# A change to a kernel

A Trainium2 kernel in raw Bass. Each change is traced through the code before it is run; then its result is given, and at the end why.

## The inputs

From the reference program:

~~~python
D_MODEL = 2048
BATCH = 1
SEQ = 256
DEPTH = 1
ATTN_WIDTH = D_MODEL // 2
ATTN_HEAD_DIM = 128
N_ATTN_HEADS = ATTN_WIDTH // ATTN_HEAD_DIM
SSM_WIDTH = D_MODEL - ATTN_WIDTH
SSM_HEAD_DIM = 64
N_SSM_HEADS = SSM_WIDTH // SSM_HEAD_DIM
N_SSM_GROUPS = 2
SSM_HEADS_PER_GROUP = N_SSM_HEADS // N_SSM_GROUPS
D_STATE = 128
SSM_CONV = 4
SSM_CHUNK = 256
SSM_CONV_CH = SSM_WIDTH + 2 * N_SSM_GROUPS * D_STATE
MOBA_BLOCK = 256
MOBA_TOPK = 3
MOBA_Q_CHUNK = 32
REL_BUCKETS = 32
REL_MAX_DIST = 128
FFN_DIM = 5632
FFN_CONV = 3
IN_COLS = 3 * ATTN_WIDTH + 2 * SSM_WIDTH + 2 * N_SSM_GROUPS * D_STATE + N_SSM_HEADS
EPS = 1e-6
GRID_W = 64
MEM_LEN = 256
NA_HEADS = 8
NA_HEAD_DIM = 128
NA_WIDTH = NA_HEADS * NA_HEAD_DIM
NA_ROWS_MAX = 8
NA_COLS = 16
MLA_HEADS = 8
MLA_Q_RANK = 512
MLA_KV_RANK = 256
MLA_NOPE_DIM = 128
MLA_ROPE_DIM = 64
MLA_V_DIM = 128
MLA_QK_DIM = MLA_NOPE_DIM + MLA_ROPE_DIM
MLA_WIDTH = MLA_HEADS * MLA_V_DIM
ROPE_THETA = 10000.0
Q_BLOCK = 128
X_HEADS = 4
def setup_inputs(seed=0):
    out = dict(first_inputs(seed))
    for name, value in second_inputs(seed + 1).items():
        if name != "x":
            out[name + "_2"] = value
    return out
def setup_inputs(seed=0):
    import zlib
    import numpy as np
    out = dict(_drawn_inputs(seed))
    spreads = {}
    factors = {'norm_mix_g': 2.761,
     'conv_ssm_b': 8.0,
     'd_skip': 4.111,
     'ssm_norm_g': 3.47,
     'norm_ffn_g': 3.278,
     'conv_ffn_b': 8.0,
     'ln_mix_2': 2.926,
     'q_norm_2': 8.0,
     'kv_norm_2': 4.916,
     'na_out_norm_2': 5.122,
     'mla_out_norm_2': 5.479,
     'ln_mem_2': 8.0,
     'mem_norm_2': 8.0,
     'ln_ffn_2': 5.037,
     'final_norm_2': 2.789}
    for name, (base, spread) in spreads.items():
        noise = np.random.default_rng([zlib.crc32(name.encode()), seed]).standard_normal(out[name].shape)
        drawn = base * np.exp(spread * noise) if base else spread * noise
        out[name] = __import__('jax').numpy.asarray(drawn.astype(out[name].dtype))
    for name, factor in factors.items():
        out[name] = (out[name] * factor).astype(out[name].dtype)
    return out
~~~

## The kernel

This version passes the check below. Parts that the changes do not touch are left out, as marked.

~~~python
from contextlib import ExitStack
import numpy as np
import concourse.bass as bass
from concourse import mybir
F32 = mybir.dt.float32
F32R = mybir.dt.float32r
I32 = mybir.dt.int32
ALU = mybir.AluOpType
ACT = mybir.ActivationFunctionType
AX_X = mybir.AxisListType.X
P = 128
D = 2048
S = 256
# ... lines 14 to 25 left out
REL = 512
GRID = 64
# ... lines 28 to 39 left out
G0, _g = {}, 0
for _name, _n in GROUPS:
    G0[_name] = _g
# ... lines 43 to 46 left out
ADA_AT, ADA_TURN, ADA_LAST, ADA_SEM = [], [], [], []
# ... lines 48 to 89 left out
NORM = {_n: _i + 1 for _i, _n in enumerate(["mem", "mix", "mixs", "moba", "ffn", "lnmix", "qkv", "na", "mla"])}
# ... lines 91 to 115 left out
def block_program(nc, stream, ada, xT, memT, vecs, consts, onehot, relb, rpb_dram, fin_row, out, rel_small,
                  rel_dram, k_dram, v_dram):
    ctx = ExitStack()
    with ctx:
        def sb(name, shape, dt=F32):
            return ctx.enter_context(nc.sbuf_tensor(name, shape, dt))
        def sem(name):
            return ctx.enter_context(nc.semaphore(name))
# ... lines 124 to 129 left out
        arena = sb("arena", [P, 15 * 1024])
        with nc.sbuf_tensor("work", [P, 4096], F32) as work, nc.sbuf_tensor("rstd", [P, 3 * S], F32) as rstd:
# ... lines 132 to 139 left out
        ones = sb("ones", [P, P])
        mod = sb("mod", [P, 6, 16])
        small = sb("small", [P, 64])
# ... lines 143 to 156 left out
        qx_r, kx_r = region(0, 16), region(2, 16)
# ... lines 158 to 168 left out
        ps = ctx.enter_context(nc.psum_tensor("ps", [P, 8, 512], F32))
        tab_row = stage_v[0:8, 0:REL]
        dt_row = stage_v[0:16, REL:REL + S]
        def xtok(t, lo, n):
            half, at = lo // 512, lo % 512
            return stage_v[:, lo:lo + n] if t == 0 else v_r[:, half, 512 + at:512 + at + n]
        scratch = arena[:, 14336:15360]
        row_a, row_b, row_c = rstd[:, 0:S], rstd[:, S:2 * S], rstd[:, 2 * S:3 * S]
# ... lines 177 to 180 left out
        EARLY4 = arena[:, 10240:11264]
        fin_ln = small[:, 48:64]
        fin_sq, fin_v, fin_u, fin_y = small[:, 48:56], small[:, 56:58], small[:, 58:60], small[:, 60:62]
# ... lines 184 to 187 left out
        def tok(i, t):
            return small[:, 40 + 4 * i + t:41 + 4 * i + t]
        tok_v, tok_u = small[:, 16:18], small[:, 18:20]
        TOKENS = {"na": small[:, 20:22], "mla": small[:, 22:24], "lnmem": small[:, 24:26], "lnffn": small[:, 40:42]}
# ... lines 192 to 195 left out
        def quad_turned_at(q):
            return ps[:, 4 + 2 * (q % 2):6 + 2 * (q % 2), :].rearrange("p b (c t) -> p (b c) t", t=S)
        def staging(k):
# ... lines 199 to 204 stand in the diff
            return sq[:, k % 2, 0:n * S].rearrange("p (c t) -> p c t", t=S)
        def tmp_of(k):
            return tmp[:, k % 2, :].rearrange("p (c t) -> p c t", t=S)
# ... lines 208 to 213 left out
        def early(k):
            return arena[:, 10240 + k * S:10240 + (k + 1) * S]
# ... lines 216 to 219 left out
        def stage(g):
            return arena[:, g * 1024:(g + 1) * 1024]
# ... lines 222 to 229 left out
        evac = [sem("evac0"), sem("evac1")]
# ... lines 231 to 234 left out
        fold_ready, dts_ready, zsq_ready = sem("fold_ready"), sem("dts_ready"), sem("zsq_ready")
# ... lines 236 to 242 left out
        reload_done, y_scaled = sem("reload_done"), sem("y_scaled")
# ... lines 244 to 260 left out
        r_ready, r_summed, row_ready = sem("r_ready"), sem("r_summed"), sem("row_ready")
        tok_ps, tok_ready = sem("tok_ps"), sem("tok_ready")
        last_res, last_sq = sem("last_res"), sem("last_sq")
        wa_pair, log_ready, root_ready = sem("wa_pair"), sem("log_ready"), sem("root_ready")
        fs_ready, fh_ready, fl_ready = sem("fs_ready"), sem("fh_ready"), sem("fl_ready")
        xr_ready, mod_scaled = sem("xr_ready"), sem("mod_scaled")
        taps_ready = sem("taps_ready")
# ... lines 268 to 273 stand in the diff
        def const(name, a=0, b=None):
            width = dict(CONST)[name]
# ... lines 276 to 284 left out
        def acc_tok(G):
            return ps[:, 2 * (G % 2):2 * (G % 2) + 2, :]
        def acc_b(c):
            return ps[:, 4 + 2 * c:6 + 2 * c, :].rearrange("p b (c t) -> p (b c) t", t=S)
        def ada_slot(n):
            at = ADA_AT[n] - 15360
            return arena[:, ADA_AT[n]:ADA_AT[n] + 1024] if at < 0 else work[:, 3072 + at:4096 + at]
# ... lines 292 to 305 left out
        def _(sp):
# ... lines 307 to 311 left out
            def ada_row(n):
# ... lines 313 to 320 left out
                if n == ADA_X:
                    sp.wait_ge(r_ready, NORM["mixs"])
# ... lines 323 to 391 left out
        def _(pool):
            pool.memset(ones[:, :], 1.0).then_inc(ones_ready, 1)
# ... lines 394 to 403 left out
        def _(act):
# ... lines 405 to 419 left out
            def group_done(halves):
                act.wait_ge(half_used, halves)
# ... lines 422 to 425 left out
            def square2(k, src, n=4):
                if k >= 2:
                    act.wait_ge(sq2_done, k - 1)
                act.activation(sq2(k, n), src, ACT.Square).then_inc(sq2_ready, 1)
            def res_quad(q):
                return res[:, 4 * q:4 * q + 4, :]
            def operand(name, q, at, free):
# ... lines 433 to 435 left out
                act.copy(a_hi[:, at:at + 4, :], tmp_of(k)).then_inc(ah_ready, 1)
            def load_bias(u, kind, h):
                slot = bias[:, u % 2, :]
                if kind == "moba":
                    for qt in range(2):
                        src = bass.AP(rel_dram.tensor, h * P * REL + S - 1 - P * qt, [[REL - 1, P], [1, seen(u, qt)]])
                        act.dma_start(slot[:, keys(u, qt)], src).then_inc(bias_landed[u % 2], 16)
                else:
                    act.dma_start(slot, rpb_dram[h]).then_inc(bias_landed[u % 2], 16)
            def exp_head(u):
                act.wait_ge(max_ready, u + 1)
                src = logit[:, u % 2, :] if u < 16 else ps[:, 4 + u % 2, :]
                for qt in range(2):
                    ins = act.activation(prob[:, u % 2, keys(u, qt)], src[:, keys(u, qt)],
                                         ACT.Exp, bias=small[:, 4 * (u % 2) + qt:4 * (u % 2) + qt + 1],
                                         scale=1.0 if u < 16 else 192 ** -0.5,
# ... lines 452 to 461 left out
            def head_operand(u, queries, at, gain, free):
# ... lines 463 to 466 left out
                act.activation(a_hi[:, at, :], o, ACT.Copy, scale=gain).then_inc(ah_ready, 1)
# ... lines 468 to 471 left out
            act.activation(small[:, 16:32], col("c", 0, 16), ACT.Silu).then_inc(c_ready, 1)
            memory = region(0, 16)
            def memory_pair(k):
                if k >= 4:
                    act.wait_ge(mem_low, k - 3)
                for j in range(2):
                    c = 2 * k + j
                    act.activation(mem_scaled(k)[:, j, :], memory[:, c, :], ACT.Copy, scale=col("mem_g", c))
                    ins = act.activation(a_hi[:, c, :], memory[:, c, :], ACT.Copy, scale=col("mem_g", c))
# ... lines 481 to 491 left out
            act.dma_start(con[:, :], consts).then_inc(s_const, 16)
            def spill_out(g):
# ... lines 494 to 499 stand in the diff
                t = tmp_of(k)
                for j in range(4):
                    c = 4 * q + j
                    ins = act.activation(t[:, j, :], t[:, j, :], ACT.Identity, bias=mod[:, 1, c:c + 1],
                                         scale=mod[:, 0, c:c + 1])
                ins.then_inc(tmp_ready, 1)
                operand("mix", q, 4 * q, 58 + 2 * q)
            for h in range(2, 64):
# ... lines 508 to 513 left out
                    act.wait_ge(rel_row, 1)
                    act.dma_start(rel_small, tab_row).then_inc(scr_stored, 16)
                if h in (29, 31, 33, 35):
# ... lines 517 to 533 stand in the diff
                    act.wait_ge(mod_scaled, 1)
                    mix_operand(0)
# ... lines 536 to 546 stand in the diff
            spill_out(7)
            for g in range(2):
                spill_out(g)
            hx, hb, hq = H0["xs"], H0["bz"], H0["qkv"]
            def rel_rows(j):
                dst = bass.AP(rel_dram.tensor, 2 * j * P * REL, [[REL, P], [P * REL, 2], [1, REL]])
                src = bass.AP(rel_small.tensor, 2 * j * REL, [[0, P], [REL, 2], [1, REL]])
                act.dma_start(dst, src).then_inc(scr_stored, 16)
            def first_taps(name, g, j, par):
                act.wait_ge(half_used, H0[name] + 8 * g + 8)
                for c in range(4):
                    act.activation(conv[:, par, c, :], acc(G0[name] + g)[:, c, :], ACT.Identity,
                                   scale=col("cs_w", 4 * (4 * j + c) + 3), bias=col("cs_b", 4 * j + c))\
# ... lines 560 to 563 left out
            def conv_silu(G, dst, par):
                act.wait_ge(evac[G % 2], G // 2 + 1)
                act.activation(dst, conv[:, par], ACT.Silu).then_inc(silu_ready, 1)
# ... lines 567 to 594 left out
            def qkv_out(g):
# ... lines 596 to 604 left out
                else:
                    j = g - 4
                    act.copy(v_r[:, :, 512 * j:512 * j + 512], acc_tok(G)).then_inc(evac[G % 2], 1)
# ... lines 608 to 661 left out
            act.wait_ge(r_summed, NORM["mixs"])
            rows2 = rstd[:, 0:2 * S]
            act.activation(rows2, ps[:, 6, :], ACT.Ln, scale=1.0 / 512, bias=small[:, 36:37]).then_inc(log_ready, 1)
            act.wait_ge(log_ready, 1)
            act.activation(rows2, rows2, ACT.Exp, scale=-0.5).then_inc(root_ready, 1)
# ... lines 667 to 702 left out
            act.wait_ge(r_summed, NORM["ffn"])
            act.activation(row_b, ps[:, 4, 0:S], ACT.Ln, scale=1.0 / D, bias=small[:, 36:37]).then_inc(log_ready, 1)
            act.wait_ge(log_ready, 2)
            act.activation(row_a, row_b, ACT.Exp, scale=-0.5).then_inc(root_ready, 1)
# ... lines 707 to 788 left out
            def res_turned(q):
                if q == 0:
                    act.wait_ge(tok_ready, 2)
# ... lines 792 to 833 left out
            def side(i):
# ... lines 835 to 842 left out
                if i in (14, 15):
                    j = i - 14
                    G = G0["ukv"] + 2 + j
                    group_done(H0["ukv"] + 3 + j)
                    if j == 0:
                        act.wait_ge(tok_ready, 3)
                    for t in range(2):
                        ins = act.activation(v2_r[:, t, 512 * j:512 * j + 512], acc_tok(G)[:, t, :], ACT.Copy,
                                             scale=tok(1, t))
# ... lines 852 to 871 left out
            hb2, hx = H0["wb2"], H0["xq"]
            his(hb2 + 5, 2)
# ... lines 874 to 881 stand in the diff
                residual_ready(from_)(q)
                for t in range(2):
# ... lines 884 to 912 left out
            def exp_x(u):
                act.wait_ge(max_ready, u + 1)
                for qt in range(2):
                    ins = act.activation(prob[:, u % 2, qt * S:(qt + 1) * S], ps[:, 4, qt * S:(qt + 1) * S],
                                         ACT.Exp, bias=small[:, 4 * (u % 2) + qt:4 * (u % 2) + qt + 1],
                                         scale=512 ** -0.5,
# ... lines 919 to 923 left out
            def xq_staged(x):
                if x == 0:
                    act.wait_ge(tok_ready, 4)
                stage_out(4 + x, G0["xq"] + x, hx + 8 * x + 8, lambda t: token("lnmem", t))
            def xo_high(q, src):
                act.wait_ge(half_used, hx + 26 + 2 * q)
                act.copy(a_hi[:, 4 * q:4 * q + 4, :], src).then_inc(ah_ready, 1)
# ... lines 931 to 972 left out
            def gate_silu(g, i=None):
                halves = hg + 8 * g + 8
                act.wait_ge(half_used, halves if i is None else i * 16 + halves)
                for t in range(2):
                    ins = act.activation(conv[:, g % 2, t, :], acc_tok(G0["gu"] + g)[:, t, 0:S], ACT.Silu,
                                         scale=tok(0, t))
                ins.then_inc(silu_ready, 1)
            his(hg + 12, 3)
            act.wait_ge(tok_ready, 5)
# ... lines 982 to 1001 left out
            def fin2_square(q, t):
                at = 2048 + q % 2 * 1024 + 512 * t
# ... lines 1004 to 1010 left out
            def fin2_scaled(t):
                act.wait_ge(fin_ready, t + 1)
                for q in range(2):
                    y = res_tok(q)[:, t, :]
                    act.activation(y, y, ACT.Copy, scale=fin_y[:, t:t + 1]).then_inc(out_scaled if q == 0 else out_own, 1)
# ... lines 1016 to 1028 left out
        def _(pe):
# ... lines 1030 to 1033 left out
            def half_T(h, out4, c0, first, last, chunks=4, i=None, step=0):
# ... lines 1035 to 1037 left out
                for k in range(2):
                    for f in range(chunks):
# ... lines 1040 to 1042 left out
                        pe.matmul(o, w_hi[:, h % SLOTS, w], a_lo[:, c0 + k, :], start=False, stop=False,
                                  skip_group_check=True)
# ... lines 1045 to 1130 left out
            def half_of(kind, name, n, per=8, c0=0, al=None):
                g, s = n // per, n % per
                G, h = G0[name] + g, H0[name] + n
                if s == 0:
                    pe.wait_ge(evac[G % 2], G // 2)
                if al is not None and s % 2 == 0:
                    al_quad(al + s // 2 + 1)
                if kind == "T":
                    half_T(h, acc(G), c0 + 2 * s, s == 0, s == per - 1)
                else:
                    half_N(h, acc_tok(G), c0 + 2 * s, s == 0, s == per - 1)
            def ada_sum(s, bank=7, at=0):
                pe.wait_ge(fold_ready, 2 * s + 2)
# ... lines 1144 to 1146 left out
                for r in range(4):
                    mm = pe.matmul(ps[32 * r:32 * r + 32, bank, at:at + 16], const("fold"), blocks[:, r, :],
                                   start=True, stop=True, skip_group_check=True)
                mm.then_inc(ada_summed, 1)
            def row_sums(name, *sums_):
                pe.wait_ge(r_ready, NORM[name])
                for o, parts in sums_:
                    for k, r in enumerate(parts):
                        mm = pe.matmul(o, ones[:, :], r, start=k == 0, stop=k == len(parts) - 1,
                                       skip_group_check=True)
                mm.then_inc(r_summed, 1)
            def token_sums(name, o, part_):
                pe.wait_ge(r_ready, NORM[name])
                for t in range(2):
                    mm = pe.matmul(o[:, t:t + 1], part_[:, t * P:(t + 1) * P], ones[:, 0:1], start=True, stop=True,
                                   skip_group_check=True)
                mm.then_inc(r_summed, 1)
            def transposed(src, o):
                for t in range(2):
# ... lines 1166 to 1172 stand in the diff
                    pe.matmul(ps[0:8, 1, 0:S], tab_rel, tab_hot[:, 0:S],
# ... lines 1174 to 1187 stand in the diff
                if n == 62:
                    ada_sum(1)
# ... lines 1190 to 1196 stand in the diff
            G, h = G0["dt"], H0["dt"]
            pe.wait_ge(evac[G % 2], G // 2)
            wait_half(h)
            wait_half(h + 1)
            o = acc_tok(G)[0:16, 0, 0:S]
            for k in range(16):
                w = slice(k * 16, (k + 1) * 16)
                pe.matmul(o, w_hi[:, h % 4, w], a_hi[:, k, :], start=k == 0, stop=False, skip_group_check=True)
                pe.matmul(o, w_hi[:, h % 4, w], a_lo[:, k, :], start=False, stop=False, skip_group_check=True)
                mm = pe.matmul(o, w_lo[:, h % SLOTS, w], a_hi[:, k, :], start=False, stop=k == 15,
                               skip_group_check=True)
            mm.then_inc(half_used, 2)
            def turn_steps():
                pe.wait_ge(dt_copied, 1)
                for t in range(2):
                    mm = pe.transpose(acc_tok(G0["dt"])[:, 1, 16 * t:16 * t + 16], dt_row[:, t * P:(t + 1) * P],
                                      ident[0:16, 0:16])
                mm.then_inc(dt_turned, 1)
            for n in range(24):
# ... lines 1216 to 1219 left out
                half_of("T", "bz", n)
# ... lines 1221 to 1231 left out
            pe.wait_ge(fold_ready, 7)
# ... lines 1233 to 1241 left out
            for g in range(2):
                pe.matmul(ps[:, 4 + g, 0:S], bc_r[:, g, 0:P], bc_r[:, 2 + g, :], start=True, stop=True,
                          skip_group_check=True)
                pe.matmul(ps[:, 4 + g, S:S + P], bc_r[:, g, P:S], bc_r[:, 2 + g, P:S], start=True,
                          stop=True, skip_group_check=True).then_inc(gram_ready, 1)
            def segment(h):
# ... lines 1248 to 1255 left out
                for k, r in enumerate((seg_hi, seg_lo)):
                    mm = pe.matmul(o[:, P:S], ones_r[:, :], r[:, h % 2, S:S + P], start=False, stop=k == 1,
                                   skip_group_check=True)
# ... lines 1259 to 1285 left out
            def scores(u):
# ... lines 1287 to 1289 left out
                if u == 1:
                    pe.wait_ge(fold_ready, ADA_X // 16)
# ... lines 1292 to 1295 left out
                for qt in range(2):
                    o = ps[:, 4 + u % 2, keys(u, qt)]
                    a = slice(qt * P, (qt + 1) * P)
                    if u < 16:
                        mm = pe.matmul(o, q_r[:, h, a], k_r[:, h, 0:seen(u, qt)], start=True, stop=True,
                                       skip_group_check=True)
                    else:
                        pe.matmul(o, qn_r[:, h, a], kn_r[:, h, :], start=True, stop=False, skip_group_check=True)
                        mm = pe.matmul(o, ckv_r[:, h // 2, a], ckv_r[:, 6 + h % 2, :], start=False, stop=True,
                                       skip_group_check=True)
# ... lines 1306 to 1309 left out
            def turn(u):
# ... lines 1311 to 1314 left out
                if u < 8:
                    for kt, qt in ((0, 0), (0, 1), (1, 1)):
                        at = keys(u, qt).start + kt * P
# ... lines 1318 to 1364 left out
            for p in range(2):
                for s in range(4):
# ... lines 1367 to 1369 left out
                    for k in range(2):
                        for f in range(2 * p, 2 * p + 2):
                            w = slice(k * 512 + f * P, k * 512 + (f + 1) * P)
                            o, c = acc(G)[:, f, :], 2 * s + k
                            pe.matmul(o, w_hi[:, h % SLOTS, w], a_hi[:, c, :], start=c == 0 and f % 2 == 0, stop=False,
                                      skip_group_check=True)
# ... lines 1376 to 1384 left out
            pe.wait_ge(row_ready, 2)
            pe.wait_ge(r_ready, NORM["ffn"])
# ... lines 1387 to 1396 left out
            mm.then_inc(r_summed, 1)
# ... lines 1398 to 1413 left out
            def down(name, hs0):
# ... lines 1415 to 1437 left out
                def last_step(n):
                    pe.wait_ge(hl_ready, hs0 + n + 1)
                    for t in range(2):
                        a = slice(t * P, (t + 1) * P)
                        for s in range(4):
# ... lines 1443 to 1446 left out
                            for k in range(2):
                                w = slice(k * 512, k * 512 + 512)
                                pe.matmul(o, a_hi[:, c0 + k, a], w_hi[:, h % SLOTS, w], start=False, stop=False,
                                          skip_group_check=True)
                                pe.matmul(o, a_lo[:, c0 + k, a], w_hi[:, h % SLOTS, w], start=False, stop=False,
                                          skip_group_check=True)
# ... lines 1453 to 1499 left out
            def rotate(G, chunks):
                pe.wait_ge(evac[G % 2], G // 2)
                for j, c in enumerate(chunks):
                    mm = pe.matmul(acc(G)[:, j, :], const("rot"), ckv_r[:, c, :], start=True, stop=True,
                                   skip_group_check=True)
# ... lines 1505 to 1512 left out
            pe.wait_ge(row_ready, 3)
# ... lines 1514 to 1529 left out
            pe.matmul(ps[:, 5, 0:S], const("rot"), ckv_r[:, 6, :], start=True, stop=True,
                      skip_group_check=True).then_inc(rot_ready, 1)
# ... lines 1532 to 1537 left out
            pe.wait_ge(row_ready, 4)
# ... lines 1539 to 1580 left out
            pe.wait_ge(tok_ready, 3)
            scores(8)
            for u in range(8, 24):
# ... lines 1584 to 1589 left out
                if u == 18:
                    pe.wait_ge(row_ready, 5)
# ... lines 1592 to 1602 left out
            def xq_half(n):
                half_of("N", "xq", n, al=al_before("lnmem") if n < 8 else None)
            def xo_half(n):
# ... lines 1606 to 1609 left out
                if g == 0 and s % 2 == 0:
                    al_quad(al_before("xo") + s // 2 + 1)
                half_N(H0["xo"] + n, acc_tok(G), 2 * s, s == 0, s == 7)
# ... lines 1613 to 1618 stand in the diff
                        mm = pe.matmul(ps[:, 4, qt * S:(qt + 1) * S], qx_r[:, 4 * x + c, qt * P:(qt + 1) * P],
                                       kx_r[:, 4 * x + c, :], start=c == 0, stop=c == 3, skip_group_check=True)
                mm.then_inc(s_ready, 1)
# ... lines 1622 to 1629 left out
            def values_x(u):
# ... lines 1631 to 1636 left out
                for c in range(4):
                    for kt in range(2):
                        w = slice((4 * x + c) * P, (4 * x + c + 1) * P)
                        mm = pe.matmul(x_out()[:, c, :], vx_r[:, kt, w], probT[:, u % 2, kt * S:(kt + 1) * S],
                                       start=kt == 0, stop=kt == 1, skip_group_check=True)
# ... lines 1642 to 1648 stand in the diff
                if n % 8 == 7 and n < 32:
                    turn_x(24 + n // 8)
                if n % 8 == 1 and n > 8:
# ... lines 1652 to 1658 left out
            for n in range(16):
                half_of("N", "gu", n, al=al_before("lnffn") if n < 8 else None)
            groups("N", "gu", 2, 22)
            down("down2", 22)
        @block.vector
        def _(dve):
# ... lines 1665 to 1672 left out
            def ada_narrow(n):
# ... lines 1674 to 1697 left out
                at = 32 * (hs % 2) + 16 * u
# ... lines 1699 to 1703 left out
                else:
                    ins.then_inc(fold_ready, 1)
                    dve.wait_ge(fold_ready, hs + 1)
            def ada_row(n):
# ... lines 1708 to 1711 left out
                if k == 0 and hs >= 2:
                    dve.wait_ge(fold_ready, hs - 1 if n < NARROW else hs)
# ... lines 1714 to 1727 left out
            def fold_half(hs, sums):
                s, p = hs // 2, hs % 2
                at = 13312 if hs >= 10 else 12288 if hs == 8 else 11264
                t = arena[:, at:at + 1024]
                dve.wait_ge(fold_ready, hs) if hs else None
# ... lines 1733 to 1736 left out
                dve.tensor_reduce(folded[:, s % 2, 32 * p:32 * p + 32], t.rearrange("p (b i) -> p b i", i=32), AX_X,
                                  ALU.add).then_inc(fold_ready, 1)
# ... lines 1739 to 1743 left out
            def ada_mod(s, bank=7, at=0):
                dve.wait_ge(ada_summed, s + 1)
                sl = ADA_ORDER[s]
                dve.tensor_tensor(mod[:, s, :], ps[:, bank, at:at + 16], col("b_ada", 16 * sl, 16), ALU.add)\
                   .then_inc(mod_ready, 1)
                dve.wait_ge(mod_ready, s + 1)
                if sl in (1, 4):
                    g = col("mix_g" if sl == 1 else "ffn_g", 0, 16)
                    dve.scalar_tensor_tensor(out=mod[:, s, :], in0=mod[:, s, :], scalar=1.0, in1=g,
                                             op0=ALU.add, op1=ALU.mult).then_inc(mod_scaled, 1)
                    dve.wait_ge(mod_scaled, 1 if sl == 1 else 2)
            def root(v, u, y):
                link(dve.tensor_scalar(u.bitcast(I32), v.bitcast(I32), 1, None, ALU.logical_shift_right))
                settle()
                link(dve.tensor_scalar(y.bitcast(I32), u.bitcast(I32), -1.0, float(0x5F3759DF), ALU.mult,
                                       ALU.add))
                settle()
                for _ in range(3):
                    link(dve.scalar_tensor_tensor(out=u, in0=v, scalar=-0.5, in1=y, op0=ALU.mult,
                                                  op1=ALU.mult))
                    settle()
                    link(dve.tensor_tensor(u, u, y, ALU.mult))
                    settle()
                    link(dve.scalar_tensor_tensor(out=y, in0=u, scalar=1.5, in1=y, op0=ALU.add,
                                                  op1=ALU.mult))
                    settle()
            def means(name, *sums_):
                dve.wait_ge(r_summed, NORM[name])
# ... lines 1772 to 1774 left out
            def add_up(k, dst, n=4):
                dve.wait_ge(sq2_ready, k + 1)
                dve.tensor_reduce(dst, sq2(k, n).rearrange("p c t -> p t c"), AX_X, ALU.add).then_inc(sq2_done, 1)
            def joined(k, first, dst):
                dve.wait_ge(sq2_done, k + 1)
                dve.tensor_reduce(dst, first.rearrange("p (c t) -> p t c", t=S), AX_X, ALU.add).then_inc(r_ready, 1)
            def parts_ready(k):
                dve.wait_ge(sq2_done, k + 1)
                dve.engine_nop().then_inc(r_ready, 1)
            def low(name, q, at, src):
                dve.wait_ge(ah_ready, al_before(name) + q + 1)
                dve.tensor_tensor(a_lo[:, at:at + 4, :], src, a_hi[:, at:at + 4, :].bitcast(F32),
                                  ALU.subtract).then_inc(al_ready, 1)
            def low_of_ring(name, q, at):
                low(name, q, at, tmp_of(tmp_before(name) + q))
            def res_quad(q):
                return res[:, 4 * q:4 * q + 4, :]
            def token_scaled(name, q, n):
                if q >= 2:
# ... lines 1794 to 1801 stand in the diff
                        ins = dve.transpose(y[:, :, :, 32 * a:32 * a + 32], x[:, :, :, 32 * b:32 * b + 32])
                return ins
            def stage_turned(k, G, dst):
                dve.wait_ge(evac[G % 2], G // 2 + 1)
                turned(staging(k), dst).then_inc(staged_turned, 1)
            def quad_in(name, q):
                if q >= 2:
                    dve.wait_ge(al_ready, al_before(name) + q - 1)
                turned(res_tok(q), quad_turned_at(q)).then_inc(quad_turned, 1)
# ... lines 1811 to 1817 left out
            def out_residual(q, G, halves, name=None):
                dve.wait_ge(half_used, halves)
                for t in range(2):
                    y = res_tok(q)[:, t, :]
                    ins = dve.scalar_tensor_tensor(out=y, in0=acc_tok(G)[:, t, :], scalar=token(name, t) if name else 1.0,
# ... lines 1823 to 1825 left out
            def token_norm(name, n):
# ... lines 1827 to 1833 left out
                dve.engine_nop().then_inc(tok_ready, 1)
            def out_rows(dst, G, row, halves, n=4):
                dve.wait_ge(half_used, halves)
                dve.tensor_tensor(dst, acc(G)[:, 0:n, :], over_chunks(row, n), ALU.mult).then_inc(evac[G % 2], 1)
            def tok_copy(at, n, src, width=2):
                dve.wait_ge(tok_ps, n)
                dve.tensor_copy(small[:, at:at + width],
                                ps[:, 7, src:src + width * P].rearrange("p (t n) -> p t n", n=P)[:, :, 0])\
                   .then_inc(tok_ready, 1)
            def front(u):
                dve.wait_ge(s_ready, u + 1)
                src = ps[:, 4 + u % 2, :]
                neg = small[:, 4 * (u % 2):4 * (u % 2) + 2]
                lo = keys(u, 0).start
                if u < 16:
# ... lines 1849 to 1856 left out
                    src = logit[:, u % 2, :]
# ... lines 1858 to 1881 left out
            def heads_sum(n, src, dst):
                dve.wait_ge(hsq_ready, n)
                dve.tensor_reduce(dst, src.rearrange("p c t -> p t c"), AX_X, ALU.add).then_inc(r_ready, 1)
# ... lines 1885 to 1912 left out
            def convolve(dst, src, w, b, taps, signal, extra=None, first=None):
# ... lines 1914 to 1917 left out
                for shift in range(1, taps):
                    if first is None or shift > 1:
                        settle(extra)
                    for c in range(4):
                        if first is not None and shift == 1:
                            dve.wait_ge(tap_ready, first + c // 2 * 2 + 2)
                        ins = dve.scalar_tensor_tensor(out=dst[:, c, shift:S], in0=src[:, c, 0:S - shift],
                                                       scalar=w(c, taps - 1 - shift),
                                                       in1=dst[:, c, shift:S], op0=ALU.mult, op1=ALU.add)
# ... lines 1927 to 1935 left out
            dve.engine_nop().then_inc(evac[G % 2], 1)
            link(dve.memset(tab_row[:, S:REL], MASKED))
            dve.memset(small[:, 36:37], EPS)
# ... lines 1939 to 1946 left out
            add_up(0, early(0))
            add_up(1, early(1))
# ... lines 1949 to 1951 left out
            dve.tensor_copy(tab_row[:, 0:S], ps[0:8, 1, 0:S]).then_inc(rel_row, 1)
            add_up(2, early(2))
# ... lines 1954 to 1974 stand in the diff
                    if q == 3:
                        joined(7, EARLY4, row_b)
                if h == 40:
                    boundary(0)
                if h == 43:
                    means("mix", (ps[:, 6, 0:S], D))
                    root(ps[:, 6, 0:S], ps[:, 6, S:2 * S], row_a)
                if h == 62:
                    boundary(1)
                ada_rows(rows_by(h))
                if h in (45, 48):
                    q = (45, 48).index(h)
# ... lines 1987 to 2004 left out
            dve.tensor_copy(dt_row, acc_tok(G)[0:16, 0, 0:S]).then_inc(dt_copied, 1)
# ... lines 2006 to 2020 left out
            dve.wait_ge(fold_ready, 6)
# ... lines 2022 to 2090 left out
            dve.engine_nop().then_inc(r_ready, 1)
# ... lines 2092 to 2142 left out
            dve.engine_nop().then_inc(row_ready, 1)
# ... lines 2144 to 2172 left out
            dve.engine_nop().then_inc(evac[G % 2], 1)
            dve.wait_ge(r_summed, NORM["ffn"])
            dve.engine_nop().then_inc(sq2_done, 1)
# ... lines 2176 to 2238 left out
            dve.wait_ge(fold_ready, 10)
# ... lines 2240 to 2299 left out
            root(v1, u1, row_c)
            link(dve.scalar_tensor_tensor(out=v2, in0=v2, scalar=1.0 / D, in1=row_c, op0=ALU.mult, op1=ALU.mult))
            settle()
            link(dve.tensor_tensor(v2, v2, row_c, ALU.mult))
            settle()
            link(dve.tensor_scalar(v2, v2, EPS, None, ALU.add))
            settle()
            root(v2, u2, row_b)
            dve.tensor_tensor(row_a, row_b, row_c, ALU.mult).then_inc(row_ready, 1)
# ... lines 2309 to 2315 stand in the diff
            add_up(K0["qkv"] + 1, part(1), n=2)
            parts_ready(21)
            def win2_out(dst, g):
                stage_turned(g - 2, win2_group(g), dst)
# ... lines 2320 to 2337 left out
            def turned_in_banks(n, G, chunks):
# ... lines 2339 to 2345 left out
                dve.engine_nop().then_inc(rot_done, 1)
            turned_key()
            win2_out(q_r[:, 4:8, :], 3)
            means("qkv", (ps[:, 6, 0:S], 512), (ps[:, 6, S:2 * S], 256))
            root(ps[:, 6, :], ps[:, 5, :], rstd[:, S:3 * S])
# ... lines 2351 to 2357 stand in the diff
                for t in range(2):
                    ins = dve.tensor_scalar(dst[:, t, :], acc_tok(G)[:, t, :], tok(i, t), None, ALU.mult)
# ... lines 2360 to 2364 left out
            def side(i):
# ... lines 2366 to 2370 left out
                if i == 9:
                    out_rows(qn_r[:, 0:4, :], G0["uq"] + 1, row_b, hq2 + 4)
                if i == 10:
                    out_rows(qn_r[:, 4:8, :], G0["uq"] + 2, row_b, hq2 + 6)
                if i == 11:
                    turned_in_banks(2, G0["rot"], 4)
                if i == 13:
                    out_rows(kn_r[:, 4:8, :], G0["ukv"] + 1, row_c, hk2 + 2)
                if i in (20, 22, 26, 30):
                    mix_out("wa2", (20, 22, 26, 30).index(i), "na")
# ... lines 2381 to 2386 left out
            for u in range(8, 24):
# ... lines 2388 to 2404 left out
                if u == 17:
                    dve.wait_ge(r_summed, NORM["na"])
                    dve.tensor_scalar(tok_v, ps[:, 6, S:S + 2], 1.0 / 1024, EPS, ALU.mult, ALU.add).then_inc(row_ready, 1)
                    dve.wait_ge(row_ready, 5)
                    root(tok_v, tok_u, TOKENS["na"])
            late_low(23)
            heads_sum(24, qn_r, part(0))
            dve.wait_ge(r_summed, NORM["mla"])
# ... lines 2413 to 2415 left out
            root(v, u, TOKENS["mla"])
# ... lines 2417 to 2422 left out
                    turned_low("lnmem", q - 1)
            turned_low("lnmem", 3)
# ... lines 2425 to 2433 stand in the diff
                    xo_low(2, x_out())
                dve.wait_ge(s_ready, u + 1)
                neg = small[:, 4 * (u % 2):4 * (u % 2) + 2]
                link(dve.tensor_reduce(neg, ps[:, 4, :].rearrange("p (q k) -> p q k", q=2), AX_X, ALU.max,
                                       negate=True))
# ... lines 2439 to 2444 stand in the diff
            ho = H0["xo"]
            def xo_out(q):
# ... lines 2447 to 2461 left out
            def gated(g):
                G, base = G0["gu"] + g, 25 + g + 1
                dve.wait_ge(silu_ready, base)
                dve.tensor_tensor(conv[:, g % 2, 2:4, :], acc_tok(G)[:, :, S:2 * S], conv[:, g % 2, 0:2, :], ALU.mult)                   .then_inc(evac[G % 2], 1)
# ... lines 2466 to 2492 left out
            def last_out(q, t):
                dve.wait_ge(tok_done, 2 * t + q - 1)
                token_residual(q, t, acc_tok(G0["down2"] + q)).then_inc(last_y, 1)
# ... lines 2496 to 2556 left out
    after = (p[:, None] > p[None, :]).astype(np.float32)
# ... lines 2558 to 2576 left out
def _near(rpb):
# ... lines 2578 to 2582 left out
    row, at = np.broadcast_arrays(7 + r - 2 * qt - q // GRID, np.clip(15 - c + k, 0, 30))
# ... lines 2584 to 2624 left out
    turned = lambda x: x[0].T.reshape(16, P, S).transpose(1, 0, 2)
# ... lines 2626 to 2644 left out
~~~

## The check

Each version is built for the chip and then run in the instruction-level simulator with its race detector on. The run must end, and the outputs must be finite and agree with the reference within bounds. A version can fail by a data race, a semaphore race, a deadlock, NaN or inf, wrong values, a read of memory that it has not written, or a refusal by the build. The simulator fills memory that was never written with NaN and refuses most reads of bytes that still belong to an earlier tile.

## Change 1, to the kernel above

~~~diff
--- before.py
+++ after.py
@@ -199,6 +199,9 @@
             at = k % 2 * 1024
             s = arena[:, 12288 + at:13312 + at] if k < 4 else work[:, at:at + 1024]
             return s.rearrange("p (t n) -> p t n", t=2)
+        def key_stage(g):
+            at = 12288 + g * 1024 if g < 2 else g * 1024
+            return arena[:, at:at + 1024].rearrange("p (t n) -> p t n", t=2)
         def over_chunks(row, n):
             return row.unsqueeze(1).broadcast_to([P, n, S])
         def sq2(k, n=4):
@@ -268,6 +271,7 @@
         fg_ready, hsq_ready = sem("fg_ready"), sem("hsq_ready")
         staged_turned = sem("staged_turned")
         ckv_high, ckv_low = sem("ckv_high"), sem("ckv_low")
+        keys_landed, keys_turned = sem("keys_landed"), sem("keys_turned")
         tsq_ready, quad_turned = sem("tsq_ready"), sem("quad_turned")
         def col(name, i=0, n=1):
             return vec[:, V0[name] + i:V0[name] + i + n]
@@ -494,6 +498,13 @@
                 G = G0["xk"] + g
                 act.wait_ge(evac[G % 2], G // 2 + 1)
                 act.dma_start(k_dram[g] if g < 4 else v_dram[g - 4], stage(g)).then_inc(spill[g], 16)
+            MEMORY_OUT = (10, 18, 26, 34, 42, 50, 57)
+            def memory_out(g):
+                G = G0["xk"] + g
+                st = stage(g).rearrange("p (t n) -> p t n", t=2)
+                for t in range(2):
+                    ins = act.activation(st[:, t, :], acc_tok(G)[:, t, :], ACT.Copy, scale=tok(0, t))
+                ins.then_inc(evac[G % 2], 1)
             def mix_operand(q):
                 k = tmp_before("mix") + q
                 act.wait_ge(xr_ready, q + 1)
@@ -517,17 +528,13 @@
                     q = (29, 31, 33, 35).index(h)
                     act.wait_ge(s_res[q], 16)
                     square2(K0["mix"] + q, res_quad(q))
-                if h in (44, 50, 57):
-                    g = (44, 50, 57).index(h)
-                    group_done(40 + 8 * g)
-                    G = G0["xv"] + g
+                if h in MEMORY_OUT:
+                    g = MEMORY_OUT.index(h)
+                    group_done(8 + 8 * g)
                     if g == 0:
                         act.wait_ge(tok_ready, 1)
-                    st = stage(4 + g).rearrange("p (t n) -> p t n", t=2)
-                    for t in range(2):
-                        ins = act.activation(st[:, t, :], acc_tok(G)[:, t, :], ACT.Copy, scale=tok(0, t))
-                    ins.then_inc(evac[G % 2], 1)
-                    if g == 2:
+                    memory_out(g)
+                    if g == 6:
                         spill_out(6)
                 if h == 61:
                     act.wait_ge(mod_ready, 2)
@@ -536,11 +543,7 @@
                 if h == 62:
                     mix_operand(1)
             group_done(64)
-            G = G0["xv"] + 3
-            st = stage(7).rearrange("p (t n) -> p t n", t=2)
-            for t in range(2):
-                ins = act.activation(st[:, t, :], acc_tok(G)[:, t, :], ACT.Copy, scale=tok(0, t))
-            ins.then_inc(evac[G % 2], 1)
+            memory_out(7)
             mix_operand(2)
             his(67, 1)
             mix_operand(3)
@@ -874,8 +877,8 @@
             act.wait_ge(r_ready, NORM["mla"])
             act.wait_ge(al_ready, al_before("mla") + 8)
             for j in range(4):
-                act.dma_start(kx_r[:, 4 * j:4 * j + 4, :], k_dram[j].rearrange("p (c t) -> p c t", t=S))\
-                   .then_inc(reload_done, 16)
+                act.dma_start(key_stage(j), k_dram[j].rearrange("p (t n) -> p t n", t=2)).then_inc(keys_landed, 16)
+            for j in range(4):
                 act.dma_start(vx_r[:, :, 512 * j:512 * j + 512], v_dram[j].rearrange("p (t n) -> p t n", t=2))\
                    .then_inc(reload_done, 16)
             def squares(name, q, from_):
@@ -1166,7 +1169,6 @@
                     mm = pe.transpose(o[:, t * P:(t + 1) * P], src[:, t * P:(t + 1) * P], ident)
                 mm.then_inc(tok_ps, 1)
             ident = const("ident")
-            early4 = [early(k) for k in range(4)]
             for n in range(64):
                 if n == 2:
                     pe.wait_ge(rel_landed, 32)
@@ -1174,14 +1176,17 @@
                               start=True, stop=True).then_inc(rel_ps, 1)
                 if n == 8:
                     pe.wait_ge(ones_ready, 1)
-                    row_sums("mem", (ps[:, 7, 0:S], early4))
+                    pe.wait_ge(r_ready, NORM["mem"])
+                    for t in range(2):
+                        for k in range(4):
+                            mm = pe.matmul(ps[:, 7, t:t + 1], early(k)[:, t * P:(t + 1) * P], ones[:, 0:1], start=k == 0,
+                                           stop=k == 3, skip_group_check=True)
+                    mm.then_inc(r_summed, 1)
                 if n == 8:
                     pe.wait_ge(rel_row, 1)
                 if n == 40:
                     pe.wait_ge(s_const, 16)
-                    pe.wait_ge(row_ready, 1)
-                    pe.wait_ge(fold_ready, 2)
-                    transposed(row_c, ps[:, 7, S:2 * S])
+                    pe.wait_ge(tok_ready, 1)
                     ada_sum(0)
                 if n == 43:
                     row_sums("mix", (ps[:, 6, 0:S], [row_b]))
@@ -1190,7 +1195,7 @@
                 if n < 8:
                     pe.wait_ge(mem_low, n + 1)
                 if n < 32:
-                    half_of("T", "xk", n)
+                    half_of("N", "xk", n)
                 else:
                     half_of("N", "xv", n - 32)
             groups("T", "xs", 0, 2, al=al_before("mix"))
@@ -1613,6 +1618,7 @@
             def scores_x(u):
                 x = u - 24
                 pe.wait_ge(staged_turned, 5 + x)
+                pe.wait_ge(keys_turned, 2 * x + 2)
                 pe.wait_ge(exp_done, u)
                 for qt in range(2):
                     for c in range(4):
@@ -1642,7 +1648,7 @@
                 mm.then_inc(o_ready, 1)
             for n in range(8):
                 xq_half(n)
-            pe.wait_ge(reload_done, 128)
+            pe.wait_ge(reload_done, 64)
             for n in range(40):
                 if n % 8 == 4 and n < 32:
                     scores_x(24 + n // 8)
@@ -1794,8 +1800,8 @@
                     dve.wait_ge(al_ready, al_before(name) + q - 1)
                 dve.tensor_tensor(tmp_of(tmp_before(name) + q), res_quad(q), over_chunks(row_a, 4), ALU.mult)\
                    .then_inc(xr_ready, 1)
-            def turned(src, dst):
-                for a in range(4):
+            def turned(src, dst, rows=range(4)):
+                for a in rows:
                     for b in range(4):
                         x = src[32 * a:32 * a + 32].rearrange("p t (c n) -> p c t n", c=4)
                         y = dst[32 * b:32 * b + 32].rearrange("p c (t n) -> p c t n", t=2)
@@ -1954,21 +1960,13 @@
             add_up(3, early(3))
             parts_ready(3)
             ada_rows(4)
-            v, u = ps[:, 7, 0:S], ps[:, 7, S:2 * S]
+            v, u = ps[:, 7, 0:2], ps[:, 7, 2:4]
             means("mem", (v, D))
-            root(v, u, row_c)
+            root(v, u, small[:, 40:42])
             dve.engine_nop().then_inc(row_ready, 1)
-            def boundary(s):
-                ada_mod(s)
-                if s == 0:
-                    tok_copy(40, 1, S)
-                    dve.wait_ge(tok_ready, 1)
+            dve.engine_nop().then_inc(tok_ready, 1)
+            boundary = ada_mod
             for h in range(7, 64):
-                if h % 8 == 0 and h <= 32:
-                    g = h // 8 - 1
-                    G = G0["xk"] + g
-                    st = stage(g).rearrange("p (c t) -> p c t", t=S)
-                    out_rows(st, G, row_c, h)
                 if h in (30, 32, 34, 36):
                     q = (h - 30) // 2
                     add_up(K0["mix"] + q, early(q))
@@ -2309,7 +2307,7 @@
             dve.wait_ge(row_ready, 3)
             hw2 = H0["win2"]
             out_rows(ckv_r[:, 0:4, :], win2_group(0), row_a, hw2 + 8)
-            tok_copy(40, 3, 0, 4)
+            tok_copy(40, 2, 0, 4)
             out_rows(ckv_r[:, 4:7, :], win2_group(1), row_a, hw2 + 16, 3)
             dve.wait_ge(tok_ready, 2)
             add_up(K0["qkv"], part(0))
@@ -2351,7 +2349,7 @@
             dve.engine_nop().then_inc(row_ready, 1)
             win2_out(k_r[:, 0:4, :], 4)
             win2_out(k_r[:, 4:8, :], 5)
-            tok_copy(44, 4, S)
+            tok_copy(44, 3, S)
             dve.wait_ge(tok_ready, 3)
             def out_tok(dst, G, i, halves):
                 dve.wait_ge(half_used, halves)
@@ -2425,9 +2423,19 @@
             token_norm("lnmem", 8)
             def xo_low(q, src):
                 low("xo", q, 4 * q, src)
+            def keys_half(g, part_):
+                if g == 0 and part_ == 0:
+                    dve.wait_ge(keys_landed, 64)
+                turned(key_stage(g), kx_r[:, 4 * g:4 * g + 4, :], rows=(2 * part_, 2 * part_ + 1)).then_inc(keys_turned, 1)
+            keys_half(0, 0)
+            keys_half(0, 1)
             for x in range(4):
                 u = 24 + x
+                if x >= 2:
+                    dve.wait_ge(keys_turned, 2 * x + 2)
                 stage_turned(u - 20, G0["xq"] + x, qx_r[:, 4 * x:4 * x + 4, :])
+                if x < 3:
+                    keys_half(x + 1, 0)
                 if x == 2:
                     xo_low(0, qx_r[:, 0:4, :])
                 if x == 3:
@@ -2439,6 +2447,8 @@
                 settle()
                 dve.tensor_scalar(neg, neg, 512 ** -0.5, None, ALU.mult).then_inc(max_ready, 1)
                 back(u)
+                if x < 3:
+                    keys_half(x + 1, 1)
                 if x == 2:
                     xo_low(1, qx_r[:, 4:8, :])
             xo_low(3, x_out())
~~~

### Trace

1. Hunks in diff order.
 - `key_stage(g)`: arena 12288, 13312, 2048, 3072 for g = 0..3, 1024 columns each, viewed `p t n`.
 - New semaphores `keys_landed`, `keys_turned`.
 - ACT: `memory_out(g)` writes `stage(g)` scaled by `tok(0, t)` and increments `evac`. It runs at h = 10, 18, 26, 34, 42, 50, 57, and for g = 7 after the loop.
 - ACT reload: four key DMAs go to `key_stage` (`keys_landed`), four value DMAs to `vx_r` (`reload_done`).
 - PE: "mem" sums become token sums in `ps[:, 7, 0:2]`; the row transpose at n = 40 goes; "xk" uses kind "N".
 - PE: `scores_x` gains a wait on `keys_turned`; `reload_done` 128 becomes 64.
 - DVE: `turned` gains `rows`; the root for "mem" writes `small[:, 40:42]`; four `out_rows` go; `boundary = ada_mod`.
 - DVE: `tok_copy` thresholds become 2 and 3; `keys_half` is called around the x loop.

2. Token sums. For t = 0, k runs 0..3 with start at k = 0, then t = 1 does the same. Does the second start spoil column 0? The Trainium skill's PSUM page says such a start clears the bits of the whole bank in the written quadrants, not the data. Column 0 has had its fourth matmul by then, so its value stays. The operands are `early(k)[:, 128]` as stationary and `ones[:, 0:1]` as moving, giving [128, 1], the shape that `token_sums` uses. `ones_ready` and `r_ready` are waited on first, and `r_summed` rises once as before.

3. Root. `v = ps[:, 7, 0:2]`, `u = ps[:, 7, 2:4]`, y in `small`. Do two PSUM tensor inputs meet in one DVE instruction? The steps take v with y, u with y, u with y; y is SBUF each time, so one PSUM input each. `u` is first written from v by the shift. The last `settle()` precedes both `engine_nop` increments, so `tok_ready` = 1 means y is written. `small[:, 40:42]` is `tok(0, 0)` and `tok(0, 1)`, exactly what `memory_out` reads.

4. Bank 7 afterwards. At n = 40 `ada_sum(0)` writes columns 0:16, over v and u. PE first waits `tok_ready` 1, after the root. The removed `fold_ready` 2 wait stands again inside `ada_sum`: `2 * s + 2` = 2. The removed `row_ready` wait belonged to the removed transpose.

5. Semaphore counts. One transpose left `tok_ps`, so 3 becomes 2 and 4 becomes 3. `tok_ready` still receives its first increment, now from the nop, so the later waits for 2, 3, 4 and 5 keep their meaning. `row_ready` still gets its first increment. `boundary` as `ada_mod` keeps the calls with s = 0 and 1.

6. Group layout. `half_N` puts tokens on partitions and 512 columns in each of two banks; both kinds index weights by `k * 512`, so the same half serves. "xv" already uses this with the same `a_hi`, `a_lo`. The relative-table matmul at n = 2 uses bank 1. Does it strike the open xk group? `acc_tok` spans two banks, picked by G's parity. The value of `G0["xk"]` is left out. `rel_row` is awaited at n = 8, before the second group, which fits the first group standing on banks 2 and 3. The diff does not alter the bank choice of that matmul.

7. Evacuation and deadlock. ACT at h = 10 waits `half_used` 8 and `tok_ready` 1. `tok_ready` needs DVE's root, which needs PE's sums, issued after half 7. Do those need a later ACT step? Halves 0..7 need ACT's work up to h = 4. DVE's squares come from ACT's earlier memory work. PE group 2 begins at n = 16 and needs `memory_out(0)`, which ACT reaches at h = 10. Middle: h = 34 waits for 32 halves. Last: `group_done(64)` then `memory_out(7)`. No cycle shows. The loads behind `ada_rows(4)` are left out.

8. Spills. `spill_out(g)` waits for `evac` of its group, which ACT itself now raises for g = 0..3. A spill placed ahead of its own `memory_out` would stop ACT for ever. Groups 6, 7, 0 and 1 print after their outputs. The calls for 2..5 are left out; groups 4 and 5 were already ACT's own, at h = 44 and 50. Nothing printed places 2 or 3 too early.

9. Overwriting the memory input. `stage(0..3)` lies on arena 0..4096, and `memory = region(0, 16)` presumably shares it. `half_used` 8 implies `mem_low` 8, awaited by PE for n < 8. `tok_ready` 1 follows `add_up(3, ...)`. Both readers are thus ordered before ACT's write. DVE now runs ahead without the `half_used` waits; its next writes of `early(q)` follow `r_summed` in its own order, after PE has read the old sums.

10. Reload. ACT waits `r_ready` for "mla" and eight lows of "mla" before the DMAs. The "mla" increment comes from the `heads_sum` that reads `qn_r`, so that read is over. Could `key_stage(0)` or (1) still be `staging`? `staging(0..3)` served the win2 groups turned into `q_r`, `k_r` before attention; `stage_turned(4 + x)` uses `work`. Is `part(0)` there, for PE's token sums? Its address is left out; it was written for "qkv" about when win2 staging was in use, which suggests another place. The target of `squares` is also left out.

11. DMA counting. Four keys give `keys_landed` 64, and DVE waits for the full 64; four values give `reload_done` 64, and PE waits for 64. The skill's DMA page makes only the full count proof of landing, and these are full counts with no later sharer printed.

12. Turning. `keys_half(g, 0)` takes rows 0, 1 and `keys_half(g, 1)` rows 2, 3, each with four b: 8 blocks of 32 x 32, 16 in all, covering `kx_r[:, 4g:4g+4, :]`. Source `p t (c n)` to destination `p c (t n)` puts channel on partitions and tokens along the row, which `scores_x` expects. Kind and memories equal those of `stage_turned`.

13. Overlap with `qx_r`. With `region(0, 16)` at column 0, chunks 8..11 are 2048..3072, `key_stage(2)`, and 12..15 are `key_stage(3)`. `keys_turned`: 2 before the loop, 4 after x = 0, 6 after x = 1, 8 after x = 2. DVE waits 6 before writing `qx_r[:, 8:12]` and 8 before `qx_r[:, 12:16]`, so both stages are read first. That wait also covers DVE overlap between its own instructions.

14. PE side. `scores_x(24)` needs 2, (25) 4, (26) 6, (27) 8. For u = 25 the fourth increment follows `back(24)`, which depends on scores 24, issued at n = 4, before scores 25 at n = 12. For u = 27 the eighth follows `back(26)`. No loop closes.

15. Weighing. No printed line yields a fault. The riskiest new access is the reload into 2048..4096 and its overwriting by `qx_r`; `dve.wait_ge(keys_turned, 2 * x + 2)` closes the second half, and the ACT waits on "mla" support the first. What remains open is in left-out lines: spills 2 and 3, then the addresses of squares and partial sums. The forecast is a pass.

Verdict before the run: it passes the check (chance of passing: 75 in 100).

### Result

The version passed the check. It also gave the right result on a Trainium2 chip.

## Why change 1 passed

A near version failed with a data race:

~~~text
RaceCondition: Single-core race (core 0)
WRITE(arena) without proper synchronization with prior op READ(arena) which is DVE instruction #1767, but this WRITE is only synchronized with DVE instructions through #1766.
Prior Instruction I-16545 : DVE StreamTranspose out=[dt.float32@arena_set+6208:[[15360, 32], [128, 8], [1, 32]]] in=[dt.float32@arena_set+985088:[[15360, 32], [128, 4], [512, 2], [1, 32]]] 
Current Instruction I-16556 : DVE StreamTranspose out=[dt.float32@arena_set+985088:[[15360, 32], [128, 8], [1, 32]]] in=[dt.float32@work_set+64:[[4096, 32], [128, 4], [512, 2], [1, 32]]] 
~~~

From that version to this one:

~~~diff
--- before.py
+++ after.py
@@ -2432,4 +2432,6 @@
             for x in range(4):
                 u = 24 + x
+                if x >= 2:
+                    dve.wait_ge(keys_turned, 2 * x + 2)
                 stage_turned(u - 20, G0["xq"] + x, qx_r[:, 4 * x:4 * x + 4, :])
                 if x < 3:
~~~

The riskiest place is the reuse of arena columns 2048 to 4096. `key_stage(2)` and `key_stage(3)` lie there until `keys_half` has turned them into `kx_r`. `stage_turned` then writes `qx_r[:, 8:12, :]` at x = 2 and `qx_r[:, 12:16, :]` at x = 3 over the same bytes.

Both accesses are DVE instructions, and the message shows that the checker does not take DVE program order as ordering a write after an earlier read. This rule comes from the message. The Trainium skill's VectorE page gives only the neighbouring one: the DRAIN does not make a same-engine read-after-write safe.

The near version lacks `if x >= 2: dve.wait_ge(keys_turned, 2 * x + 2)`. Offset 985088 is 64 * 15360 + 2048: partition 64, column 2048. The read I-16545 is the first transpose instruction of `keys_half(2, 1)`, issued at the end of x = 1; its output 6208 is column 6144 + 64. The write I-16556 takes `work` column 64, the x = 2 `stage_turned(6, ...)`. DVE was synchronised only through #1766, one short of this read, #1767.

With the line, x = 2 waits for 6, which includes the increment of `keys_half(2, 1)`; x = 3 waits for 8, which includes that of `keys_half(3, 1)`. The near version on a chip: not run.

The trace in hindsight. The forecast was right, and step 13 decided it: it found the overlap, counted 2, 4, 6, 8, and named the need to order DVE against itself. Step 12 miscounts: 8 and 16 are the transpose instructions of a half and of a group. Each moves 4 x 2 blocks of 32 x 32, as the `[128, 4], [512, 2], [1, 32]` of the message shows, so a half is 64 blocks and a group 128; the coverage it claims still holds. 

Step 13 assumed "`region(0, 16)` at column 0"; the near message's column 2048 for `qx_r[:, 8:12, :]` confirms it. Steps 6, 7 and 8 rested on left-out lines: `G0["xk"]`, the loads behind `ada_rows(4)`, and the spills of groups 2 to 5. Step 9 presumed that `memory` shares the stage columns, and step 10 guessed at the place of `part(0)`. The pass settles these doubts for the simulated run; the right result on the chip is a separate run.

To carry over. When a change stages data in a buffer that the same DVE queue later overwrites, check for a semaphore wait between the last read and the first overwrite, and count that its threshold includes the last half read.
